# A change to a kernel

A Trainium2 kernel in raw Bass. Each change is traced through the code before it is run; then its result is given, and at the end why.

## The inputs

From the reference program:

~~~python
D_MODEL = 1024
BATCH = 1
SEQ = 256
DEPTH = 2
CTX_LEN = 256
GRID_W = 64
ROPE_BASE = 10000.0
NORM_EPS = 1e-6
LN_EPS = 1e-5
NEG_INF = -1e30
N_MOD = 9
FFN_RES = 0.5
D_FF = 2816
A_HEADS = 8
A_KV_HEADS = 2
A_HEAD_DIM = 64
A_WINDOW = 128
A_BLOCK = 128
B_CH = 512
B_KERNEL = 31
A_Q_W = A_HEADS * A_HEAD_DIM
A_KV_W = A_KV_HEADS * A_HEAD_DIM
AB_IN_W = A_Q_W + 2 * A_KV_W + 2 * B_CH
AB_OUT_W = A_Q_W + B_CH
C_HEADS = 8
C_Q_LORA = 256
C_KV_LORA = 256
C_NOPE = 128
C_ROPE = 64
C_V = 128
C_BLOCK = 128
kernel_name = "hybrid_prefix_dit_macaron_block"
_drawn_inputs = setup_inputs
def setup_inputs(seed: int = 0) -> dict:
    key = jax.random.key(seed)
    ks = jax.random.split(key, 32)
    f32 = jnp.float32
    n_even = (DEPTH + 1) // 2
    n_odd = DEPTH // 2
    def w(k, shape, fan_in, gain=1.0):
        return jax.random.normal(k, shape, f32) * (gain * fan_in ** -0.5)
    def ones_noise(k, shape):
        return 1.0 + 0.02 * jax.random.normal(k, shape, f32)
    def small(k, shape):
        return 0.02 * jax.random.normal(k, shape, f32)
    return {
        "x": jax.random.normal(ks[0], (BATCH, SEQ, D_MODEL), f32),
        "c": jax.random.normal(ks[1], (BATCH, D_MODEL), f32),
        "ctx": jax.random.normal(ks[2], (BATCH, CTX_LEN, D_MODEL), f32),
        "c_ctx": jax.random.normal(ks[3], (D_MODEL,), f32),
        "w_mod": w(ks[4], (DEPTH, D_MODEL, N_MOD * D_MODEL), D_MODEL, 0.5),
        "b_mod": small(ks[5], (DEPTH, N_MOD * D_MODEL)),
        "g_norm": ones_noise(ks[6], (DEPTH, 3, D_MODEL)),
        "ffn_w_in": w(ks[7], (DEPTH, 2, D_MODEL, 2 * D_FF), D_MODEL),
        "ffn_w_out": w(ks[8], (DEPTH, 2, D_FF, D_MODEL), D_FF),
        "ab_w_in": w(ks[9], (n_even, D_MODEL, AB_IN_W), D_MODEL),
        "a_sink": 0.5 * jax.random.normal(ks[10], (n_even, A_HEADS), f32),
        "b_w_dw": w(ks[11], (n_even, B_KERNEL, B_CH), B_KERNEL),
        "b_b_dw": small(ks[12], (n_even, B_CH)),
        "b_ln_g": ones_noise(ks[13], (n_even, B_CH)),
        "b_ln_b": small(ks[14], (n_even, B_CH)),
        "ab_w_out": w(ks[15], (n_even, AB_OUT_W, D_MODEL), AB_OUT_W),
        "c_w_dq": w(ks[16], (n_odd, D_MODEL, C_Q_LORA), D_MODEL),
        "c_g_q": ones_noise(ks[17], (n_odd, C_Q_LORA)),
        "c_w_uq": w(ks[18], (n_odd, C_Q_LORA, C_HEADS * (C_NOPE + C_ROPE)), C_Q_LORA),
        "c_w_dkv": w(ks[19], (n_odd, D_MODEL, C_KV_LORA + C_ROPE), D_MODEL),
        "c_g_kv": ones_noise(ks[20], (n_odd, C_KV_LORA)),
        "c_w_uk": w(ks[21], (n_odd, C_KV_LORA, C_HEADS * C_NOPE), C_KV_LORA),
        "c_w_uv": w(ks[22], (n_odd, C_KV_LORA, C_HEADS * C_V), C_KV_LORA),
        "c_w_o": w(ks[23], (n_odd, C_HEADS * C_V, D_MODEL), C_HEADS * C_V),
        "g_final": ones_noise(ks[24], (D_MODEL,)),
    }
def setup_inputs(seed=0):
    import zlib
    import numpy as np
    out = dict(_drawn_inputs(seed))
    spreads = {}
    factors = {'b_mod': 2.697,
     'g_norm': 8.0,
     'a_sink': 8.0,
     'b_b_dw': 28.725,
     'b_ln_g': 37.213,
     'b_ln_b': 41.964,
     'c_g_q': 8.0,
     'c_g_kv': 22.354,
     'g_final': 23.341}
    for name, (base, spread) in spreads.items():
        noise = np.random.default_rng([zlib.crc32(name.encode()), seed]).standard_normal(out[name].shape)
        drawn = base * np.exp(spread * noise) if base else spread * noise
        out[name] = __import__('jax').numpy.asarray(drawn.astype(out[name].dtype))
    for name, factor in factors.items():
        out[name] = (out[name] * factor).astype(out[name].dtype)
    return out
~~~

## The kernel

This version passes the check below. Parts that the changes do not touch are left out, as marked.

~~~python
from contextlib import ExitStack
import numpy as np
import concourse.bass as bass
from concourse import mybir
P = 128
D = 1024
DT = D // P
LAT, CTX = 256, 256
TOK = LAT + CTX
D_FF = 2816
GROUPS = (8, 8, 6)
SLAB = 2048
HALF = SLAB // 2
HEADS = 8
A_DIM, A_KV, B_CH, TAPS = 64, 2, 512, 31
CT = B_CH // P
PAD = TAPS // 2
NOPE, ROPE, C_V, LORA = 128, 64, 128, 256
N_MOD = 9
MODT = N_MOD * DT
GRID_W = 64
NORM_EPS, LN_EPS = 1e-6, 1e-5
NEG = -1e30
# ... lines 24 to 30 stand in the diff
N_SLABS = W_FFN3 + FFN_SLABS
FFN_W = (W_FFN0, W_FFN1, W_FFN2, W_FFN3)
FFN_STEPS = sum(GROUPS)
FFN_OUTS = 4 * len(GROUPS)
B_FFN = (0, FFN_OUTS + 4, 2 * FFN_OUTS + 4, 3 * FFN_OUTS + 8)
B_AB = FFN_OUTS
B_MLA = 3 * FFN_OUTS + 4
MOD_FIRST = 2 * DT
MOD_STEPS = FFN_SLABS - 4
MOD_PHASES = ((0, 1, 2, 3, 4), (0, 1, 2, 3, 4), (1,), ())
# ... lines 41 to 56 left out
V_G, V_BMOD, V_GF = 0, 48, 48 + 2 * MODT
V_BDW = V_GF + DT
# ... lines 59 to 63 left out
V_WDW = V_SINK + HEADS
N_VEC = V_WDW + CT * TAPS
C_ID, C_MASK, C_COS, C_SIN = 0, P, 3 * P, 3 * P + LAT
# ... lines 67 to 69 left out
def build(nc, tokens, cond, cond_cols, vecs, consts, wmod, wstream, out):
# ... lines 71 to 73 left out
    with ExitStack() as ctx:
        def sb(name, shape, dt=F32, where=ctx):
            return where.enter_context(nc.sbuf_tensor(name, shape, dt))
        def sem(name):
            return ctx.enter_context(nc.semaphore(name))
        xT = sb("xT", [P, DT, TOK])
        a_hi = sb("a_hi", [P, DT, TOK], F32R)
        a_lo = sb("a_lo", [P, DT, TOK], F32R)
        h_hi = sb("h_hi", [P, 8, TOK], F32R)
        h_lo = sb("h_lo", [P, 8, TOK], F32R)
        raw = sb("raw", [P, 2, SLAB])
        w_hi = sb("w_hi", [P, 2, SLAB], F32R)
        w_lo = sb("w_lo", [P, 2, SLAB], F32R)
# ... lines 87 to 99 left out
        rdiag = sb("rdiag", [P, 2, P])
# ... lines 101 to 104 left out
        vec = sb("vec", [P, N_VEC])
# ... lines 106 to 111 left out
        scale = sb("scale", [P, 6, 2, DT])
# ... lines 113 to 117 left out
        den = sb("den", [P, 32])
        esink = sb("esink", [P, 32])
        rinv = sb("rinv", [P, 32])
        rv = sb("rv", [P, 4])
        ri = sb("ri", [P, 4], I32)
# ... lines 123 to 128 stand in the diff
        with ExitStack() as first:
            mring = sb("mring", [P, 4, D], where=first)
            cb = sb("cb", [P, 2, D], where=first)
            unread = sb("unread", [P, D], mybir.dt.bfloat16, where=first)
# ... lines 133 to 139 stand in the diff
        l_lo = sb("l_lo", [P, 3, TOK], F32R)
        conv = spare[:].rearrange("p (c n) -> p c n", c=CT)
        ident = cst[:, C_ID:C_ID + P]
# ... lines 143 to 150 left out
        AB_PT = [(x[:, 0], x[:, 1]) for x in (ab_pt_hi, ab_pt_lo)]
# ... lines 152 to 154 left out
        ps = [ctx.enter_context(nc.psum_tensor(f"ps{i}", [P, 512], F32)) for i in range(8)]
        OUTB = 4
        S_BANK, PT_BANK, O_BANK, NORM_BANK = (1, 4, 5), (6, 7), (0, 3), 6
        AB_S_BANK, AB_O_BANK, LN_BANK = (0, 1), 2, 3
        GLU_BANKS = ((4, 5), (6, 7), (4, 5), (4, 5))
# ... lines 160 to 166 left out
        raw_loaded = [sem(f"raw_loaded{i}") for i in range(2)]
        hi_ready = sem("hi_ready")
        lo_ready = sem("lo_ready")
        slab_done = sem("slab_done")
# ... lines 171 to 192 left out
        hhi_ready = sem("hhi_ready")
# ... lines 194 to 201 stand in the diff
        tap_add = sem("tap_add")
        step_done = sem("step_done")
        turned_done = sem("turned_done")
        rinv_ready = sem("rinv_ready")
        spread_done = sem("spread_done")
        spread_copy = sem("spread_copy")
        o_scaled = sem("o_scaled")
# ... lines 209 to 211 left out
        piece_lo = sem("piece_lo")
# ... lines 213 to 230 left out
        lat_copy = sem("lat_copy")
# ... lines 232 to 252 stand in the diff
            return slice(v * LAT, (v + 1) * LAT)
        def one_part(hi, lo, i):
# ... lines 255 to 267 stand in the diff
                n_step += 1
                MLA_SIGNAL.append((step_done, n_step))
# ... lines 270 to 314 left out
        AB_UNITS = ab_units()
        MLA_UNITS = units([(h, ((qt, 0),)) for h in range(HEADS) for qt in range(2)])
        AB_PAIRS = len(AB_UNITS) // 2
# ... lines 318 to 326 stand in the diff
            n = TOK // len(qts)
            return [(qt, key0, i * n, n) for i, (qt, key0) in enumerate(qts)]
        def pt_unit(buf, e, qts):
# ... lines 330 to 405 left out
        def _(pool):
# ... lines 407 to 409 left out
            def split_lo(w, slot):
                pool.wait_ge(hi_ready, w + 1)
                pool.tensor_tensor(w_lo[:, slot], raw[:, slot], w_hi[:, slot].bitcast(F32),
                                   ALU.subtract).then_inc(lo_ready, 1)
            def add_taps(first, last):
                for n in range(first, last):
                    c, tap = add_tap(n)
                    if n == 0:
                        pool.wait_ge(tap_first, 1)
                    if n == TAPS - 1:
                        pool.wait_ge(tap_first, 2)
                    pool.wait_ge(tap_prod, n + 1)
                    if n >= 1:
                        pool.wait_ge(tap_add, n)
                    pool.tensor_tensor(conv[:, c], conv[:, c], tap_slot(n), ALU.add).then_inc(tap_add, 1)
            def out_low(p):
                n = P * len(AB_UNITS[2 * p][1])
                pool.wait_ge(ot_hi, p + 1)
# ... lines 428 to 437 stand in the diff
                    add_taps(at, at + ADDS_AT[i])
                    at += ADDS_AT[i]
                if i >= 8 and i % 2 == 0:
                    out_low((i - 8) // 2)
            pool.wait_ge(lo_ready, W_MLA + 2)
# ... lines 443 to 449 left out
        def _(act):
            def split_hi(w, slot, base, i=None):
                value = 16 * (base // 2 + 1)
                act.wait_ge(raw_loaded[slot], value if i is None else i * 16 + value)
                act.activation(w_hi[:, slot], raw[:, slot], ACT.Copy).then_inc(hi_ready, 1)
# ... lines 455 to 505 left out
            def ffn(s, nt, tail):
                w, f, b = FFN_W[s], s * FFN_STEPS, B_FFN[s]
                for g, size in enumerate(GROUPS):
# ... lines 509 to 522 stand in the diff
                        continue
                    with act.Fori(0, 3, 2) as i:
                        for j in range(2):
                            act.wait_ge(slab_done, i + (w + j + 1))
                            act.wait_ge(raw_loaded[(w + j) % 2], i * 8 + 16 * ((w + j + 2) // 2 + 1))
# ... lines 528 to 588 left out
            def tap_products(first, last):
                for n in range(first, last):
                    c, tap = add_tap(n)
                    if n >= 3:
                        act.wait_ge(tap_add, n - 2)
                    act.activation(tap_slot(n).rearrange("p (v n) -> p v n", v=2), ypad[:, c, :, tap:tap + LAT],
                                   ACT.Copy, scale=vec[:, V_WDW + c * TAPS + tap:V_WDW + c * TAPS + tap + 1]) \
                       .then_inc(tap_prod, 1)
            def first_product(c, tap, bias):
                act.wait_ge(glu_done, c + 1)
                dst, src = conv[:, c].rearrange("p (v n) -> p v n", v=2), ypad[:, c, :, tap:tap + LAT]
                col = vec[:, V_WDW + c * TAPS + tap:V_WDW + c * TAPS + tap + 1]
                if bias:
                    act.activation(dst, src, ACT.Identity, bias=vec[:, V_BDW + c:V_BDW + c + 1],
                                   scale=col).then_inc(tap_first, 1)
# ... lines 604 to 610 stand in the diff
            def ab_high(j):
                bank, tile, (s, value), turn = AB_PIECES[j]
                if turn:
                    act.wait_ge(turned_done, AB_TURN[j])
                else:
                    act.wait_ge(s, value)
                act.activation(h_hi[:, tile], ps[bank][:], ACT.Copy).then_inc(piece_hi, 1)
            act.wait_ge(slab_done, w + 1)
            act.activation(v_rows, ps[1][:], ACT.Copy).then_inc(v_copy, 1)
            split_hi(G0, G0 % 2, G0)
            ab_high(0)
            act.wait_ge(slab_done, w + 2)
            ab_high(1)
# ... lines 624 to 634 stand in the diff
                    n = P * len(units[2 * p][1])
                    r0 = spread_at(p)
                    act.wait_ge(spread_done, p + 1)
                    if p >= 2:
                        act.wait_ge(o_scaled, p - 1)
                    act.activation(rspread[:, p % 2, 0:n], ps[AB_O_BANK][:, r0:r0 + n], ACT.Copy).then_inc(spread_copy, 1)
                if i < len(units):
# ... lines 642 to 645 left out
                    for b, (_, _, c0, width) in enumerate(spans(qts)):
                        col = cols[b]
                        last = act.activation(probs[:, i % 3, c0:c0 + width], ps[AB_S_BANK[i % 2]][:, c0:c0 + width],
                                              ACT.Exp, bias=nmax[:, col:col + 1], scale=A_DIM ** -0.5,
                                              accum_out=den[:, col:col + 1])
                    last.then_inc(exp_done, 1)
# ... lines 652 to 657 stand in the diff
                    if e >= 4:
                        act.wait_ge(pv_done, e // 2 - 1)
                    act.activation(pt_unit(AB_PT[0], e, units[e][1]), pt_bank(e, units[e][1]),
                                   ACT.Copy).then_inc(pt_hi, 1)
                if i >= 7 and i % 2:
                    p = (i - 7) // 2
                    act.wait_ge(o_scaled, p + 1)
                    act.activation(ab_out(h_hi, p), onorm[:, p % 2, 0:P * len(units[2 * p][1])],
# ... lines 666 to 686 stand in the diff
                    at += ADDS_AT[i]
                if i in (LN_UNIT + 3, LN_UNIT + 4):
                    for c in (0, 1) if i == LN_UNIT + 3 else (2, 3):
# ... lines 690 to 692 left out
                        act.activation(sq[:, c % 2], conv[:, c], ACT.Square).then_inc(stat_sq, 1)
            def ln_emit(k):
                for dst in (full[:, k % 2], a_hi[:, 4 + k]):
                    last = act.activation(dst, xn[:, k % 2], ACT.Silu, bias=vec[:, V_LNB + k:V_LNB + k + 1],
# ... lines 697 to 703 stand in the diff
            for i, nt in ((0, LAT), (1, TOK)):
                act.wait_ge(slab_done, w + i + 1)
                for t in range(2):
                    dst = latent_copies[:, 0, t * LAT:(t + 1) * LAT] if i == 0 else latent_copies[:, 1 + t]
                    act.activation(dst, ps[2 * i + t][:, 0:nt], ACT.Copy).then_inc(lat_copy, 1)
# ... lines 709 to 741 left out
        def _(dve):
# ... lines 743 to 747 left out
            def mod_dot(slot, value, n):
                dve.wait_ge(mod_loaded[slot], value)
                dve.wait_ge(mod_first, n + 1)
                dve.tensor_tensor_reduce(unread[:], mring[:, slot], cb[:, 0], 1.0, 0.0,
                                         ALU.mult, ALU.add, stage[:, 0, slot:slot + 1]).then_inc(mod_first, 1)
                dve.tensor_tensor_reduce(mring[:, slot], mring[:, slot], cb[:, 1], 1.0, 0.0, ALU.mult, ALU.add,
                                         stage[:, 1, slot:slot + 1]).then_inc(mod_dots, 1)
# ... lines 755 to 903 left out
            def split_lo(w, slot, i=None):
                dve.wait_ge(hi_ready, w + 1 if i is None else i + (w + 1))
                dve.tensor_tensor(w_lo[:, slot], raw[:, slot], w_hi[:, slot].bitcast(F32),
                                  ALU.subtract).then_inc(lo_ready, 1)
            def ffn(s, nt, tail, n0=0, finals=()):
# ... lines 909 to 913 left out
                dve.wait_ge(lo_ready, w + 2)
                phase = 0
                for g, size in enumerate(GROUPS):
# ... lines 917 to 934 stand in the diff
                        n0 += 2 * size
                    phase += 1
                    w, f = w + size, f + size
                    if g < len(finals) and finals[g]:
                        dve.wait_ge(mod_cols, n0)
# ... lines 940 to 986 left out
            def dve_taps(first, last):
                for n in range(first, last):
                    c, tap = dve_tap(n)
                    sums, whole = tap_view(ps[LN_BANK][:]), tap_view(conv[:, c])
                    if n:
                        dve.wait_ge(conv_op, n)
                    if c == 3 and tap == OWN_TAPS:
                        dve.wait_ge(tap_add, CONV_ADDS)
                        dve.tensor_tensor(whole, sums, whole, ALU.add).then_inc(conv_op, 1)
                        continue
# ... lines 997 to 1003 stand in the diff
                        ins = dve.scalar_tensor_tensor(out=whole if tap == TAPS - 1 else sums, in0=x, scalar=col,
                                                       in1=sums, op0=ALU.mult, op1=ALU.add)
                    ins.then_inc(conv_op, 1)
# ... lines 1007 to 1015 left out
            def ab_low(j):
                bank, tile, _, _ = AB_PIECES[j]
                dve.wait_ge(piece_hi, j + 1)
                dve.tensor_tensor(h_lo[:, tile], ps[bank][:], h_hi[:, tile].bitcast(F32),
# ... lines 1020 to 1025 stand in the diff
            def attention(units, u0, factor, pt_hi_buf, pt_lo_buf, out_to):
                for i in range(len(units) + 6):
                    if i < len(units):
                        h, qts, at = units[i]
# ... lines 1030 to 1106 left out
            ab_low(2)
# ... lines 1108 to 1115 stand in the diff
                if i < len(units):
                    h, qts, cols = units[i]
# ... lines 1118 to 1125 left out
                if i == 0:
# ... lines 1127 to 1137 stand in the diff
                    e = i - 3
                    qts = units[e][1]
# ... lines 1140 to 1147 stand in the diff
                if i >= 2 and i % 2 == 0 and (i - 2) // 2 < AB_PAIRS:
                    p = (i - 2) // 2
                    b = pair_cols(p)
# ... lines 1151 to 1161 stand in the diff
                    dve.wait_ge(pv_done, p + 1)
# ... lines 1163 to 1169 left out
                    last.then_inc(o_scaled, 1)
                dve_taps(at, at + max(taps - 3, 0))
                at += max(taps - 3, 0)
# ... lines 1173 to 1178 stand in the diff
                if i in (LN_UNIT + 2, LN_UNIT + 3):
                    dve.wait_ge(ln_mean, 1)
                    for c in (0, 1) if i == LN_UNIT + 2 else (2, 3):
                        dve.scalar_tensor_tensor(out=conv[:, c], in0=ps[LN_BANK][:], scalar=-1.0 / B_CH,
                                                 in1=conv[:, c], op0=ALU.mult, op1=ALU.add).then_inc(ln_cent, 1)
# ... lines 1184 to 1190 left out
                    dve.tensor_tensor(ss[:, 0], ss[:, 0], ss[:, 1], ALU.add).then_inc(stat_add, 1)
# ... lines 1192 to 1199 stand in the diff
            dve.wait_ge(mod_cols, 2 * MODT)
# ... lines 1201 to 1227 left out
        def _(pe):
# ... lines 1229 to 1488 left out
            pe.wait_ge(act_const, 2)
# ... lines 1490 to 1521 stand in the diff
                    h, qts, _ = units[i]
                    if i == 0:
                        pe.wait_ge(piece_lo, 3)
# ... lines 1525 to 1529 left out
                    for qt, key0, c0, width in spans(qts):
                        parts = ab_chunks(h, qt, key0)
                        for n, (lhs, rhs) in enumerate(parts):
                            last = pe.matmul(bank[:, c0:c0 + width], lhs, rhs, start=n == 0, stop=n == len(parts) - 1,
                                             skip_group_check=True)
                        if qt < 2:
                            m0 = P * (1 - qt)
# ... lines 1537 to 1561 stand in the diff
                    pe.wait_ge(exp_done, e + 1)
                    if e == 0:
                        pe.wait_ge(glu_done, 2)
                    if e >= 2:
                        pe.wait_ge(pt_lo, e - 1)
                    for _, _, c0, width in spans(qts):
                        b = c0 // width
                        for k in range(width // P):
                            c = (k * len(qts) + b) * P
# ... lines 1571 to 1576 stand in the diff
                    n = len(qts) * P
# ... lines 1578 to 1600 left out
            def ab_operand(k, c):
# ... lines 1602 to 1608 stand in the diff
            head("mla", w)
            pe.wait_ge(stat_ready, 1)
            token_colsum(NORM_BANK, ss[:, 0], LAT)
            pe.wait_ge(lo_ready, w + 3)
# ... lines 1613 to 1691 left out
def _ffn_slabs(w_in, w_out):
    n = D_FF // P
    gate_up = _tiles(w_in, DT, P).reshape(2, n, P, HALF)
    w_out = _tiles(w_out, n, P)
    slabs, at = [], 0
    for size in GROUPS:
        slabs.append(gate_up[:, at:at + size].transpose(1, 2, 0, 3).reshape(size, P, SLAB))
        part = w_out[:, :, at:at + size].reshape(4, 2, P, size * P).transpose(0, 2, 1, 3).reshape(4, P, 2 * size * P)
        if part.shape[2] < SLAB:
            part = np.concatenate([part, np.zeros((4, P, SLAB - part.shape[2]), part.dtype)], axis=2)
        slabs.append(part)
        at += size
    return slabs
# ... lines 1705 to 1711 stand in the diff
                               ab_w_out[aq:]], axis=0)
# ... lines 1713 to 1720 stand in the diff
    kr = np.concatenate([c_w_dkv[:, LORA:], c_w_dkv[:, LORA:]], axis=1)
    kr = _tiles(kr, DT, P).reshape(P, HALF)
    mla = [_pairs(c_w_dq, DT), _pairs(c_w_dkv[:, :LORA], DT),
           np.concatenate([kr, uq[:, :HALF]], axis=1)[None], uq[:, HALF:][None],
# ... lines 1725 to 1731 stand in the diff
def _columns(a):
    return a.reshape(-1, P).T
# ... lines 1734 to 1738 left out
    half = ROPE // 2
    inv = (np.float32(10000.0) ** (-np.arange(0, half, 2, dtype=np.float32) / np.float32(half))).astype(np.float32)
    row = (t // GRID_W).astype(np.float32)[:, None] * inv
    col = (t % GRID_W).astype(np.float32)[:, None] * inv
# ... lines 1743 to 1747 left out
    return np.ascontiguousarray(c, dtype=np.float32)
def kernel(x, c, ctx, c_ctx, w_mod, b_mod, g_norm, ffn_w_in, ffn_w_out, ab_w_in, a_sink, b_w_dw, b_b_dw,
# ... lines 1750 to 1753 left out
     ab_w_out, c_w_dq, c_g_q, c_w_uq, c_w_dkv, c_g_kv, c_w_uk, c_w_uv, c_w_o, g_final) = (
        np.asarray(a) for a in (x, c, ctx, c_ctx, w_mod, b_mod, g_norm, ffn_w_in, ffn_w_out, ab_w_in, a_sink, b_w_dw,
                                b_b_dw, b_ln_g, b_ln_b, ab_w_out, c_w_dq, c_g_q, c_w_uq, c_w_dkv, c_g_kv, c_w_uk,
                                c_w_uv, c_w_o, g_final))
    tokens = np.concatenate([x[0], ctx[0]], axis=0).T.reshape(DT, P, TOK).transpose(1, 0, 2)
    taps = b_w_dw[0].reshape(TAPS, CT, P).transpose(2, 1, 0).reshape(P, CT * TAPS)
# ... lines 1760 to 1762 left out
    arrays = {
# ... lines 1764 to 1768 left out
# ... lines 1769 to 1779 stand in the diff
# ... lines 1780 to 1782 left out
~~~

## The check

Each version is built for the chip and then run in the instruction-level simulator with its race detector on. The run must end, and the outputs must be finite and agree with the reference within bounds. A version can fail by a data race, a semaphore race, a deadlock, NaN or inf, wrong values, a read of memory that it has not written, or a refusal by the build. The simulator fills memory that was never written with NaN and refuses most reads of bytes that still belong to an earlier tile.

## Change 1, to the kernel above

~~~diff
--- before.py
+++ after.py
@@ -24,7 +24,7 @@
 FFN_SLABS = sum(g + 4 for g in GROUPS)
 W_FFN0 = 0
 W_AB = W_FFN0 + FFN_SLABS
-W_FFN1 = W_AB + 7 + 4
+W_FFN1 = W_AB + 9 + 4
 W_FFN2 = W_FFN1 + FFN_SLABS
 W_MLA = W_FFN2 + FFN_SLABS
 W_FFN3 = W_MLA + 6 + 4
@@ -123,6 +123,8 @@
         ry = sb("ry", [P, 4])
         hv = sb("hv", [P, 4])
         rt = sb("rt", [P, 4])
+        y_hi = sb("y_hi", [P, 2, LAT + 2 * PAD], F32R)
+        y_lo = sb("y_lo", [P, 2, LAT + 2 * PAD], F32R)
         with ExitStack() as turned:
             ab_pt_hi = sb("ab_pt_hi", [P, 2, 2, TOK], F32R, where=turned)
             ab_pt_lo = sb("ab_pt_lo", [P, 2, 2, TOK], F32R, where=turned)
@@ -133,7 +135,6 @@
             ypad = sb("ypad", [P, CT, 2, LAT + 2 * PAD], where=first)
             rspread = sb("rspread", [P, 2, LAT], where=first)
             onorm = sb("onorm", [P, 2, LAT], where=first)
-            rwide = sb("rwide", [P, 2, P], where=first)
         q_hi = sb("q_hi", [P, 7, TOK], F32R)
         q_lo = sb("q_lo", [P, 7, TOK], F32R)
         l_hi = sb("l_hi", [P, 3, TOK], F32R)
@@ -194,8 +195,12 @@
         hid_ready = sem("hid_ready")
         tile0_done = sem("tile0_done")
         out_free = [sem(f"out_free{i}") for i in range(2)]
+        gate_done = sem("gate_done")
         glu_sig = sem("glu_sig")
         glu_done = sem("glu_done")
+        y_hi_ready = sem("y_hi_ready")
+        y_lo_ready = sem("y_lo_ready")
+        conv_copy = sem("conv_copy")
         conv_op = sem("conv_op")
         tap_first = sem("tap_first")
         tap_prod = sem("tap_prod")
@@ -232,21 +237,20 @@
         y_ready = sem("y_ready")
         kr_zeros = sem("kr_zeros")
         stored = sem("stored")
-        OWN_TAPS = 16
+        OWN_TAPS = 12
         CONV_ADDS = 2 * (TAPS - 1) - OWN_TAPS
-        DVE_TAPS = 2 * TAPS + OWN_TAPS + 1
-        G0, G1, G2, Q23, G3 = (W_AB + 2 + n for n in range(5))
+        DVE_TAPS = TAPS + OWN_TAPS + 1
+        G0, G1, G2, G3, CA, Q23, CB = (W_AB + 2 + n for n in range(7))
         GLU_SLAB = (G0, G1, G2, G3)
-        SLAB_AT = {0: G2, 5: Q23, 10: G3}
-        TAPS_FIRST = 9
-        TAPS_AT = (4, 4, 4, 4, 3, 3, 4, 4, 4, 3, 4, 4, 4, 4, 0, 4, 4, 4, 4, 1)
-        ADDS_AT = (0, 3, 3, 3, 0, 3, 3, 3, 3, 3, 3, 3, 0, 0, 0, 3, 3, 3, 3, 2)
-        assert TAPS_FIRST + sum(TAPS_AT) == DVE_TAPS and sum(ADDS_AT) == CONV_ADDS
-        POOL_SLABS = {4: G3, 9: W_AB + 7, 14: W_AB + 8}
+        TAPS_AT = (2, 3, 4, 4, 3, 4, 4, 4, 3, 2, 1, 4, 4, 2)
+        ADDS_FIRST = 10
+        ADDS_AT = (3, 3, 3, 3, 1, 3, 3, 1, 0, 3, 3, 3, 3, 2, 2, 2)
+        assert sum(TAPS_AT) == DVE_TAPS and ADDS_FIRST + sum(ADDS_AT) == CONV_ADDS
+        POOL_SLABS = {4: CA, 8: Q23, 14: CB, 16: W_AB + 9, 20: W_AB + 10}
         def dve_tap(n):
-            return (0, n) if n < TAPS else (2, n - TAPS) if n < 2 * TAPS else (3, n - 2 * TAPS)
+            return (1, n) if n < TAPS else (3, n - TAPS)
         def add_tap(n):
-            return (1, n + 1) if n < TAPS - 1 else (3, n - (TAPS - 1) + OWN_TAPS + 1)
+            return (0, n + 1) if n < TAPS - 1 else (3, n - (TAPS - 1) + OWN_TAPS + 1)
         def tap_slot(n):
             return (ss[:, 0], ss[:, 1], tap_buf[:])[n % 3]
         def half(v):
@@ -255,13 +259,13 @@
             return [(slice(0, P), hi[:, i])], [(slice(0, P), hi[:, i], lo[:, i])]
         AB_PIECES = [(0, 4, (slab_done, W_AB + 1), True), (1, 5, (step_done, 1), False)]
         AB_PIECES += [(2 + t, t, (slab_done, W_AB + 2), True) for t in range(2)]
-        AB_PIECES += [(2 + t, t, (slab_done, Q23 + 1), True) for t in range(2, 4)]
+        AB_PIECES += [(4, 2, (step_done, 2), True), (4, 3, (slab_done, Q23 + 1), True)]
         N_AB = len(AB_PIECES)
         AB_TURN = (1, None, 2, 3, 4, 5)
         MLA_STEPS = [[("kr", 0)], [("q", 0), ("q", 1)], [("q", 2), ("q", 3)], [("q", 4), ("q", 5)]]
         MLA_STEPS += [[("kn", 2 * i), ("kn", 2 * i + 1)] for i in range(4)]
         MLA_STEPS += [[("v", 2 * i), ("v", 2 * i + 1)] for i in range(4)]
-        MLA_SIGNAL, n_step = [], 1
+        MLA_SIGNAL, n_step = [], 2
         for i in range(len(MLA_STEPS)):
             ends = {1: W_MLA + 3, 3: W_MLA + 4, 7: W_MLA + 5, 11: W_MLA + 6}.get(i)
             if ends is None:
@@ -318,9 +322,6 @@
         LN_UNIT = 20
         def spread_at(p):
             return 2 * P if len(AB_UNITS[2 * p][1]) == 1 else 0
-        def rinv_wide(p):
-            buf = (rdiag, rwide)[p % 2]
-            return buf[:, 0:len(AB_UNITS[2 * p][1])].rearrange("p b (u n) -> p b u n", u=2)
         def pair_cols(p):
             return slice(AB_UNITS[2 * p][2][0], AB_UNITS[2 * p + 1][2][-1] + 1)
         def spans(qts):
@@ -428,10 +429,15 @@
                 pool.tensor_tensor(ab_out(h_lo, p), onorm[:, p % 2, 0:n], ab_out(h_hi, p).bitcast(F32),
                                    ALU.subtract).then_inc(ot_lo, 1)
             pool.wait_ge(lo_ready, W_AB + 2)
-            for w in (G0, G1, G2, Q23):
+            for w in (G0, G1, G2):
                 split_lo(w, w % 2)
-            at = 0
+            add_taps(0, ADDS_FIRST)
+            split_lo(G3, G3 % 2)
+            at = ADDS_FIRST
             for i in range(len(AB_UNITS) + 7):
+                if i == 5:
+                    pool.wait_ge(y_hi_ready, 1)
+                    pool.tensor_tensor(y_lo[:], ypad[:, 2], y_hi[:].bitcast(F32), ALU.subtract).then_inc(y_lo_ready, 1)
                 if i in POOL_SLABS:
                     split_lo(POOL_SLABS[i], POOL_SLABS[i] % 2)
                 if i < len(ADDS_AT):
@@ -509,14 +515,14 @@
                     with act.Fori(0, size - 1, 2) as i:
                         for j in range(2):
                             act.wait_ge(slab_done, i + (w + j + 1))
-                            act.wait_ge(raw_loaded[(w + j) % 2], i * 8 + 16 * ((w + j + 2) // 2 + 1))
-                            act.activation(w_hi[:, (w + j) % 2], raw[:, (w + j) % 2],
-                                           ACT.Copy).then_inc(hi_ready, 1)
                             act.activation(sil[:, (f + j) % 2, 0:nt], ps[2 * ((f + j) % 2)][:, 0:nt],
                                            ACT.Silu).then_inc(sil_ready, 1)
                             act.wait_ge(pair_free, i + (f + j + 3))
                             act.activation(h_hi[:, ds(i + j, 1), 0:nt].rearrange("p a n -> p (a n)"),
                                            prod[:, (f + j) % 2, 0:nt], ACT.Copy).then_inc(hhi_ready, 1)
+                            act.wait_ge(raw_loaded[(w + j) % 2], i * 8 + 16 * ((w + j + 2) // 2 + 1))
+                            act.activation(w_hi[:, (w + j) % 2], raw[:, (w + j) % 2],
+                                           ACT.Copy).then_inc(hi_ready, 1)
                     w, f = w + size, f + size
                     if g == len(GROUPS) - 1:
                         tail(w, b)
@@ -604,7 +610,7 @@
                 else:
                     act.activation(dst, src, ACT.Copy, scale=col).then_inc(tap_first, 1)
             def glu_tanh(c):
-                act.wait_ge(slab_done, GLU_SLAB[c] + 1)
+                act.wait_ge(gate_done, c + 1)
                 if c:
                     act.wait_ge(glu_done, c)
                 act.activation(tanh_half, ps[GLU_BANKS[c][1]][:], ACT.Tanh, scale=0.5).then_inc(glu_sig, 1)
@@ -624,11 +630,14 @@
             ab_high(2)
             split_hi(G1, G1 % 2, G1)
             ab_high(3)
+            glu_tanh(0)
             act.wait_ge(slab_done, G0 + 1)
             split_hi(G2, G2 % 2, G2)
-            glu_tanh(0)
+            first_product(0, 0, True)
+            tap_products(0, ADDS_FIRST)
+            glu_tanh(1)
             units = AB_UNITS
-            at = 0
+            at = ADDS_FIRST
             for i in range(len(units) + 6):
                 if i >= 5 and i % 2 and (i - 5) // 2 < AB_PAIRS:
                     p = (i - 5) // 2
@@ -652,6 +661,9 @@
                     sink_cols = slice(cols[0], cols[-1] + 1, 2)
                     act.activation(esink[:, sink_cols], nmax[:, sink_cols], ACT.Exp,
                                    bias=vec[:, V_SINK + h:V_SINK + h + 1]).then_inc(sink_done, 1)
+                if i == 8:
+                    act.wait_ge(slab_done, G3 + 1)
+                    split_hi(Q23, Q23 % 2, Q23)
                 if 2 <= i < len(units) + 2:
                     e = i - 2
                     act.wait_ge(pt_done, e + 1)
@@ -666,21 +678,33 @@
                                    ACT.Copy).then_inc(ot_hi, 1)
                 if i == 0:
                     act.wait_ge(slab_done, G1 + 1)
-                    split_hi(Q23, Q23 % 2, Q23)
-                    glu_tanh(1)
-                if i == 1:
-                    first_product(1, 0, True)
+                    split_hi(G3, G3 % 2, G3)
+                if i == 2:
+                    glu_tanh(2)
                 if i == 4:
-                    glu_tanh(2)
-                    split_hi(G3, G3 % 2, G3)
+                    act.wait_ge(slab_done, G2 + 1)
+                    split_hi(CA, CA % 2, CA)
+                if i == 6:
+                    glu_tanh(3)
+                if i == 5:
+                    act.wait_ge(glu_done, 3)
+                    act.activation(y_hi[:], ypad[:, 2], ACT.Copy).then_inc(y_hi_ready, 1)
+                if i == 11:
+                    act.wait_ge(step_done, 2)
+                    ab_high(4)
+                if i == 14:
+                    act.wait_ge(slab_done, CA + 1)
+                    split_hi(CB, CB % 2, CB)
+                if i == 16:
+                    act.wait_ge(slab_done, Q23 + 1)
+                    split_hi(W_AB + 9, (W_AB + 9) % 2, W_AB + 9)
+                    ab_high(5)
+                if i == 20:
+                    act.wait_ge(slab_done, CB + 1)
+                    act.activation(conv[:, 2], ps[5][:], ACT.Identity, bias=vec[:, V_BDW + 2:V_BDW + 3],
+                                   scale=0.5).then_inc(conv_copy, 1)
+                    split_hi(W_AB + 10, (W_AB + 10) % 2, W_AB + 10)
                 if i == 9:
-                    act.wait_ge(slab_done, Q23 + 1)
-                    split_hi(W_AB + 7, (W_AB + 7) % 2, W_AB + 7)
-                    ab_high(4)
-                    ab_high(5)
-                if i == 14:
-                    glu_tanh(3)
-                    split_hi(W_AB + 8, (W_AB + 8) % 2, W_AB + 8)
                     first_product(3, OWN_TAPS, False)
                 if i < len(ADDS_AT):
                     tap_products(at, at + ADDS_AT[i])
@@ -697,7 +721,7 @@
                                           scale=vec[:, V_LNG + k:V_LNG + k + 1])
                 last.then_inc(nhi_ready, 1)
             norm_apply("ln", CT, ln_emit)
-            both_tail("ffn1", W_AB + 7, B_AB)
+            both_tail("ffn1", W_AB + 9, B_AB)
             ffn(1, TOK, lambda w, b: both_tail("ffn2", w, b))
             ffn(2, TOK, lambda w, b: both_tail("mla", w, b))
             w = W_MLA
@@ -917,18 +941,18 @@
                     with dve.Fori(0, size - 1, 2) as i:
                         for j in range(2):
                             slot = (f + j) % 2
-                            if phase in mods:
-                                mod_dot(2 * j, i * 8 + 16 * (n0 // 4 + 1), i * 2 + (n0 + 2 * j))
-                            split_lo(w + j + 2, (w + j) % 2, i)
                             dve.wait_ge(sil_ready, i + (f + j + 1))
                             dve.tensor_tensor(prod[:, slot, 0:nt], sil[:, slot, 0:nt], ps[2 * slot + 1][:, 0:nt],
                                               ALU.mult).then_inc(pair_free, 1)
                             if phase in mods:
-                                mod_dot(2 * j + 1, i * 8 + 16 * (n0 // 4 + 1), i * 2 + (n0 + 2 * j + 1))
+                                mod_dot(2 * j, i * 8 + 16 * (n0 // 4 + 1), i * 2 + (n0 + 2 * j))
                             dve.wait_ge(hhi_ready, i + (f + j + 1))
                             hi = h_hi[:, ds(i + j, 1), 0:nt].rearrange("p a n -> p (a n)").bitcast(F32)
                             lo = h_lo[:, ds(i + j, 1), 0:nt].rearrange("p a n -> p (a n)")
                             dve.tensor_tensor(lo, prod[:, slot, 0:nt], hi, ALU.subtract).then_inc(hid_ready, 1)
+                            split_lo(w + j + 2, (w + j) % 2, i)
+                            if phase in mods:
+                                mod_dot(2 * j + 1, i * 8 + 16 * (n0 // 4 + 1), i * 2 + (n0 + 2 * j + 1))
                         if phase in mods:
                             mod_store(i * 2 + n0, i * 2 + (n0 + 4))
                     if phase in mods:
@@ -997,7 +1021,7 @@
                     x, col = ypad[:, c, :, tap:tap + LAT], vec[:, V_WDW + c * TAPS + tap:V_WDW + c * TAPS + tap + 1]
                     if tap == 0:
                         dve.wait_ge(glu_done, c + 1)
-                        if c == 0:
+                        if c == 1:
                             dve.wait_ge(piece_lo, 4)
                         ins = dve.tensor_scalar(sums, x, col, vec[:, V_BDW + c:V_BDW + c + 1], ALU.mult, ALU.add)
                     else:
@@ -1020,6 +1044,7 @@
                                   ALU.subtract).then_inc(piece_lo, 1)
             def glu(c):
                 dve.wait_ge(glu_sig, c + 1)
+                dve.wait_ge(slab_done, GLU_SLAB[c] + 1)
                 dve.scalar_tensor_tensor(out=ypad[:, c, :, PAD:PAD + LAT], in0=tap_view(tanh_half), scalar=1.0,
                                          in1=tap_view(ps[GLU_BANKS[c][0]][:]), op0=ALU.add,
                                          op1=ALU.mult).then_inc(glu_done, 1)
@@ -1108,8 +1133,7 @@
             ab_turn(3)
             glu(0)
             ab_low(3)
-            at = TAPS_FIRST
-            dve_taps(0, at)
+            at = 0
             units = AB_UNITS
             for i in range(len(units) + 5):
                 taps = TAPS_AT[i] if i < len(TAPS_AT) else 0
@@ -1127,11 +1151,12 @@
                     glu(1)
                 if i == 4:
                     glu(2)
-                if i == 9:
+                if i == 8:
+                    glu(3)
+                if i == 11:
                     ab_turn(4)
+                if i == 16:
                     ab_turn(5)
-                if i == 14:
-                    glu(3)
                 dve_taps(at, at + min(taps, 1))
                 at += min(taps, 1)
                 if 3 <= i < len(units) + 3:
@@ -1140,8 +1165,9 @@
                     dve.wait_ge(pt_hi, e + 1)
                     dve.tensor_tensor(pt_unit(AB_PT[1], e, qts), pt_bank(e, qts),
                                       pt_unit(AB_PT[0], e, qts).bitcast(F32), ALU.subtract).then_inc(pt_lo, 1)
-                if i == 9:
+                if i == 11:
                     ab_low(4)
+                if i == 16:
                     ab_low(5)
                 dve_taps(at, at + max(min(taps - 1, 2), 0))
                 at += max(min(taps - 1, 2), 0)
@@ -1151,11 +1177,7 @@
                     dve.wait_ge(exp_done, 2 * p + 2)
                     dve.wait_ge(sink_done, 2 * p + 2)
                     link(dve.tensor_tensor(den[:, b], den[:, b], esink[:, b], ALU.add))
-                    if p >= 2:
-                        dve.wait_ge(spread_done, p - 1)
-                    dve.reciprocal(rinv_wide(p).rearrange("p b u n -> p (b u) n"),
-                                   den[:, b].unsqueeze(2).to_broadcast([P, 2 * len(units[2 * p][1]), A_DIM])) \
-                       .then_inc(rinv_ready, 1)
+                    dve.reciprocal(rinv[:, b], den[:, b]).then_inc(rinv_ready, 1)
                 if i >= 6 and i % 2 == 0:
                     p = (i - 6) // 2
                     n = P * len(units[2 * p][1])
@@ -1173,6 +1195,7 @@
                 if i == LN_UNIT:
                     dve.wait_ge(conv_op, DVE_TAPS)
                     dve.wait_ge(tap_add, CONV_ADDS)
+                    dve.wait_ge(conv_copy, 1)
                     link(dve.tensor_tensor(ss[:, 0], conv[:, 0], conv[:, 1], ALU.add))
                     link(dve.tensor_tensor(ss[:, 1], conv[:, 2], conv[:, 3], ALU.add))
                     dve.tensor_tensor(ss[:, 0], ss[:, 0], ss[:, 1], ALU.add).then_inc(ln_sum, 1)
@@ -1192,8 +1215,8 @@
                 if i == LN_UNIT + 6:
                     rsqrt(CALL["ln"], ps[LN_BANK][:, 0:4], 0, 1.0 / B_CH, LN_EPS)
             norm_apply("ln", LN_BANK, CT, TOK, lambda k: conv[:, k], lambda k: a_hi[:, 4 + k], lambda k: a_lo[:, 4 + k])
-            dve.wait_ge(lo_ready, W_AB + 9)
-            both_tail(1, "ffn1", W_AB + 7, B_AB)
+            dve.wait_ge(lo_ready, W_AB + 11)
+            both_tail(1, "ffn1", W_AB + 9, B_AB)
             n0 = ffn(1, TOK, lambda s, w, b: both_tail(s, "ffn2", w, b), n0, ((), (1, 0), (1, 1)))
             n0 = ffn(2, TOK, lambda s, w, b: both_tail(s, "mla", w, b), n0)
             assert n0 == 2 * MODT
@@ -1490,32 +1513,82 @@
             ffn(0, "ffn0", TOK, ffn_tail("ab"))
             w = W_AB
             head("ab", w)
-            def slab_products(slab, banks, first, last):
-                order = [(part, t, k) for part in ((0, 1), (2,)) for t in range(2) for k in range(DT)]
-                order = [(p, t, k) for part, t, k in order for p in part]
-                for n in range(first, last):
-                    part, t, k = order[n]
-                    if n == 0:
+            def slab_products(c, first, last):
+                slab = GLU_SLAB[c]
+                order = [(t, part, k) for t in (1, 0) for part in range(3) for k in range(DT)]
+                for t, part, k in order[first:last]:
+                    if (part, k) == (0, 0):
                         pe.wait_ge(hi_ready, slab + 1)
-                    if n == 4 * DT:
+                        if c >= 2:
+                            pe.wait_ge(glu_sig if t else glu_done, c if c == 3 else 1)
+                    if (part, k) == (2, 0):
                         pe.wait_ge(lo_ready, slab + 1)
                     lhs, rhs = (w_lo if part == 2 else w_hi), (a_lo if part == 1 else a_hi)
                     c0 = t * HALF + k * P
-                    ins = pe.matmul(ps[banks[t]][:], lhs[:, slab % 2, c0:c0 + P], rhs[:, k], start=part == 0 and k == 0,
+                    ins = pe.matmul(ps[GLU_BANKS[c][t]][:], lhs[:, slab % 2, c0:c0 + P], rhs[:, k],
+                                    start=part == 0 and k == 0, stop=part == 2 and k == DT - 1,
+                                    skip_group_check=True)
+                    if (part, k) == (2, DT - 1):
+                        ins.then_inc(gate_done if t else slab_done, 1)
+            def query_products(t, first, last):
+                order = [(part, k) for part in (0, 1, 2) for k in range(DT)]
+                for part, k in order[first:last]:
+                    if (part, k) == (0, 0) and t == 0:
+                        pe.wait_ge(hi_ready, Q23 + 1)
+                    if (part, k) == (2, 0) and t == 0:
+                        pe.wait_ge(lo_ready, Q23 + 1)
+                    lhs, rhs = (w_lo if part == 2 else w_hi), (a_lo if part == 1 else a_hi)
+                    c0 = t * HALF + k * P
+                    ins = pe.matmul(ps[4][:], lhs[:, Q23 % 2, c0:c0 + P], rhs[:, k], start=part == 0 and k == 0,
                                     stop=part == 2 and k == DT - 1, skip_group_check=True)
-                    if n == 6 * DT - 1:
+                    if (part, k) == (2, DT - 1):
+                        ins.then_inc(slab_done if t else step_done, 1)
+            def conv_products(slab, tap0, tap1, first, last):
+                order = [(part, tap) for part in (0, 1, 2) for tap in range(tap0, tap1)]
+                for part, tap in order[first:last]:
+                    if (part, tap) == (0, tap0):
+                        pe.wait_ge(hi_ready, slab + 1)
+                    if (part, tap) == (2, tap0):
+                        pe.wait_ge(lo_ready, slab + 1)
+                    lhs, rhs = (w_lo if part == 2 else w_hi), (y_lo if part == 1 else y_hi)
+                    c0 = (tap - tap0) * P
+                    ins = pe.matmul(ps[5][:].rearrange("p (v n) -> p v n", v=2), lhs[:, slab % 2, c0:c0 + P],
+                                    rhs[:, :, tap:tap + LAT], start=part == 0 and tap == 0,
+                                    stop=part == 2 and tap == TAPS - 1, skip_group_check=True)
+                    if (part, tap) == (2, tap1 - 1):
                         ins.then_inc(slab_done, 1)
             pe.wait_ge(v_copy, 1)
             for kt in range(4):
                 last = pe.transpose(ps[1][:, kt * P:(kt + 1) * P], v_rows[:, kt * P:(kt + 1) * P], ident)
             last.then_inc(step_done, 1)
-            slab_products(G0, GLU_BANKS[0], 0, 6 * DT)
-            slab_products(G1, GLU_BANKS[1], 0, 6 * DT)
+            slab_products(0, 0, 6 * DT)
+            slab_products(1, 0, 6 * DT)
             def ab_chunks(h, qt, k0):
                 r = slice(A_DIM * (h // 4), A_DIM * (h // 4 + 1))
                 hi, lo = [x[r, h % 4, qt * P:(qt + 1) * P] for x in (h_hi, h_lo)]
                 k_hi, k_lo = h_hi[r, 4, k0:TOK], h_lo[r, 4, k0:TOK]
                 return [(lo, k_hi), (hi, k_lo), (hi, k_hi)]
+            def projections(n):
+                i, first = n // 2, 6 * (n % 2)
+                if i < 8:
+                    slab_products(2 + i // 4, 12 * (i % 4) + first, 12 * (i % 4) + first + 6)
+                elif i in (9, 10):
+                    if n == 18:
+                        pe.wait_ge(glu_done, 4)
+                    query_products(0, 12 * (i - 9) + first, 12 * (i - 9) + first + 6)
+                elif i < 14:
+                    if n == 16:
+                        pe.wait_ge(glu_sig, 4)
+                        pe.wait_ge(y_hi_ready, 1)
+                        pe.wait_ge(y_lo_ready, 1)
+                    at = 12 * max(i - 10, 0) + first
+                    conv_products(CA, 0, 16, at, at + 6)
+                elif i < 16:
+                    if n == 28:
+                        pe.wait_ge(piece_lo, 5)
+                    query_products(1, 12 * (i - 14) + first, 12 * (i - 14) + first + 6)
+                elif i < 20:
+                    conv_products(CB, 16, TAPS, 12 * (i - 16) + first, 12 * (i - 16) + first + 6)
             units = AB_UNITS
             for i in range(len(units) + 4):
                 if i < len(units):
@@ -1537,25 +1610,7 @@
                             last = pe.matmul(bank[:, m0:m0 + P], ident_r[:], mask_r[:, qt], start=False, stop=True,
                                              skip_group_check=True)
                     last.then_inc(scores_done, 1)
-                if i >= 5 and i % 2:
-                    p = (i - 5) // 2
-                    pe.wait_ge(rinv_ready, p + 1)
-                    if p >= 1:
-                        pe.wait_ge(o_scaled, p)
-                    cols = (rdiag, rwide)[p % 2]
-                    for b in range(len(units[2 * p][1])):
-                        c0 = spread_at(p) + b * P
-                        last = pe.matmul(ps[AB_O_BANK][:, c0:c0 + P], cols[:, b], ident, start=True, stop=True)
-                    last.then_inc(spread_done, 1)
-                for first, slab in SLAB_AT.items():
-                    if first <= i < first + 4:
-                        if i == 0:
-                            pe.wait_ge(glu_done, 1)
-                        if i == 5:
-                            pe.wait_ge(glu_done, 3)
-                        if i == 10:
-                            pe.wait_ge(piece_lo, N_AB)
-                        slab_products(slab, (4, 5), 12 * (i - first), 12 * (i - first + 1))
+                projections(2 * i)
                 if 2 <= i < len(units) + 2:
                     e = i - 2
                     qts = units[e][1]
@@ -1571,6 +1626,20 @@
                             last = pe.transpose(ps[PT_BANK[e % 2]][:, c:c + P],
                                                 probs[:, e % 3, c0 + k * P:c0 + (k + 1) * P], ident)
                     last.then_inc(pt_done, 1)
+                if i >= 5 and i % 2:
+                    p = (i - 5) // 2
+                    pe.wait_ge(rinv_ready, p + 1)
+                    if p >= 1:
+                        pe.wait_ge(o_scaled, p)
+                    for b in range(len(units[2 * p][1])):
+                        c0 = spread_at(p) + b * P
+                        for u in range(2):
+                            col = units[2 * p + u][2][b]
+                            last = pe.matmul(ps[AB_O_BANK][A_DIM * u:A_DIM * (u + 1), c0:c0 + P],
+                                             rinv[:, col:col + 1].to_broadcast([P, A_DIM]), ident,
+                                             start=True, stop=True, skip_group_check=True)
+                    last.then_inc(spread_done, 1)
+                projections(2 * i + 1)
                 if i >= 5 and i % 2:
                     p = (i - 5) // 2
                     qts = units[2 * p][1]
@@ -1602,7 +1671,7 @@
                 if k < LATE:
                     return h_hi[:, O_TILE[k], c], h_lo[:, O_TILE[k], c]
                 return a_hi[:, k, c], a_lo[:, k, c]
-            both_tail("ffn1", B_AB, W_AB + 7, DT, ab_operand, ab_inputs)
+            both_tail("ffn1", B_AB, W_AB + 9, DT, ab_operand, ab_inputs)
             ffn(1, "ffn1", TOK, ffn_tail("ffn2"))
             ffn(2, "ffn2", TOK, ffn_tail("mla"))
             w = W_MLA
@@ -1705,7 +1774,7 @@
 def _pairs(w, rows):
     t = _tiles(w, rows, P)
     return t.reshape(t.shape[0] // 2, 2, P, rows * P).transpose(0, 2, 1, 3).reshape(-1, P, 2 * rows * P)
-def _stream(ffn_w_in, ffn_w_out, ab_w_in, ab_w_out, c_w_dq, c_w_uq, c_w_dkv, c_w_uk, c_w_uv, c_w_o):
+def _stream(ffn_w_in, ffn_w_out, ab_w_in, w_dw, ab_w_out, c_w_dq, c_w_uq, c_w_dkv, c_w_uk, c_w_uv, c_w_o):
     aq, akv = HEADS * A_DIM, A_KV * A_DIM
     wq = ab_w_in[:, :aq].reshape(D, 2, 4, A_DIM).transpose(0, 2, 1, 3).reshape(D, aq)
     ab_w_out = np.concatenate([ab_w_out[:aq].reshape(2, 4, A_DIM, D).transpose(1, 0, 2, 3).reshape(aq, D),
@@ -1713,8 +1782,11 @@
     wa, wg = ab_w_in[:, aq + 2 * akv:aq + 2 * akv + B_CH], ab_w_in[:, aq + 2 * akv + B_CH:]
     wconv = np.concatenate([wa.reshape(D, CT, 1, P), wg.reshape(D, CT, 1, P)], axis=2).reshape(D, 2 * B_CH)
     half, glu = aq // 2, 2 * P
-    wab = np.concatenate([ab_w_in[:, aq:aq + 2 * akv], wq[:, :half], wconv[:, :3 * glu], wq[:, half:],
-                          wconv[:, 3 * glu:]], axis=1)
+    wab = np.concatenate([ab_w_in[:, aq:aq + 2 * akv], wq[:, :half], wconv], axis=1)
+    taps = np.zeros((P, 2 * SLAB), np.float32).reshape(P, 2 * SLAB // P, P)
+    taps[np.arange(P), :TAPS, np.arange(P)] = w_dw[:, 2 * P:3 * P].T
+    taps = taps.reshape(P, 2, SLAB).transpose(1, 0, 2)
+    ab = [_pairs(wab, DT), taps[:1], _pairs(wq[:, half:], DT), taps[1:], _pairs(ab_w_out, DT)]
     uq = c_w_uq.reshape(LORA, HEADS, NOPE + ROPE)
     uq = np.concatenate([uq[:, :, :NOPE].reshape(LORA, -1), uq[:, :, NOPE:].reshape(LORA, -1)], axis=1)
     uq = _tiles(uq, 2, P).transpose(1, 0, 2, 3).reshape(P, 3 * HALF)
@@ -1725,7 +1797,7 @@
            _tiles(c_w_uk, 2, P).transpose(1, 0, 2, 3).reshape(1, P, SLAB),
            c_w_uv.reshape(2, P, D).transpose(1, 0, 2).reshape(1, P, SLAB),
            _pairs(c_w_o, DT)]
-    slabs = (_ffn_slabs(ffn_w_in[0, 0], ffn_w_out[0, 0]) + [_pairs(wab, DT), _pairs(ab_w_out, DT)]
+    slabs = (_ffn_slabs(ffn_w_in[0, 0], ffn_w_out[0, 0]) + ab
              + _ffn_slabs(ffn_w_in[0, 1], ffn_w_out[0, 1]) + _ffn_slabs(ffn_w_in[1, 0], ffn_w_out[1, 0])
              + mla + _ffn_slabs(ffn_w_in[1, 1], ffn_w_out[1, 1]))
     return np.concatenate(slabs, axis=0)
@@ -1769,11 +1841,11 @@
         "wmod": np.concatenate([w_mod[0][:, :MOD_FIRST * P].reshape(2, 4, P, 2, DT, P).transpose(4, 0, 2, 1, 3, 5)
                                 .reshape(MOD_FIRST, P, D),
                                 w_mod.transpose(0, 2, 1).reshape(2 * MODT, P, D)[MOD_FIRST:]], axis=0),
-        "wstream": _stream(ffn_w_in, ffn_w_out, ab_w_in[0], ab_w_out[0], c_w_dq[0], c_w_uq[0], c_w_dkv[0], c_w_uk[0],
+        "wstream": _stream(ffn_w_in, ffn_w_out, ab_w_in[0], b_w_dw[0], ab_w_out[0], c_w_dq[0], c_w_uq[0], c_w_dkv[0], c_w_uk[0],
                            c_w_uv[0], c_w_o[0]),
     }
     arrays = {k: np.ascontiguousarray(a) for k, a in arrays.items()}
-    nc = bacc.Bacc("TRN2", target_bir_lowering=False, num_devices=1)
+    nc = bacc.Bacc("TRN2", target_bir_lowering=False, num_devices=1, dynamic_dma_scratch_size=8192)
     args = [nc.dram_tensor(k, a.shape, mybir.dt.from_np(a.dtype), kind="ExternalInput").ap()
             for k, a in arrays.items()]
     out = nc.dram_tensor("out", [P, DT, LAT], mybir.dt.float32, kind="ExternalOutput").ap()
~~~

### Trace

1. Hunks in order.
- `W_FFN1 = W_AB + 9 + 4`: two more weight slabs.
- New SBUF `y_hi`, `y_lo`; `rwide` goes.
- New semaphores `gate_done`, `y_hi_ready`, `y_lo_ready`, `conv_copy`.
- `OWN_TAPS` 16→12; new slab order G0,G1,G2,G3,CA,Q23,CB; new `TAPS_AT`, `ADDS_FIRST`, `ADDS_AT`, `POOL_SLABS`, `dve_tap`, `add_tap`.
- `AB_PIECES` 4 and 5 move to bank 4; `n_step` starts at 2.
- `rinv_wide` goes. Pool: early adds, the `y_lo` split.
- ACT and DVE `ffn` bodies reordered. `glu_tanh` waits on `gate_done`; `glu` waits on `slab_done`.
- ACT unit loop gains splits, `y_hi`, the `conv[:, 2]` copy. DVE: `glu(3)`, turns and lows move; `rinv` is a plain reciprocal.
- PE: `slab_products`, `query_products`, `conv_products`, `projections`, and a broadcast spread.
- Host: `_stream` gets `w_dw`; `dynamic_dma_scratch_size=8192`.

2. Do the slabs on the host match the indices? `wab` has 256+256+1024 = 1536 columns, 12 tiles, 6 slabs: W_AB+0 to +5. Then `taps[:1]` at +6 = CA, `wq[:, half:]` at +7 = Q23, `taps[1:]` at +8 = CB, and `ab_w_out` takes 4 from +9. That is 13, matching the constant. W_FFN1 moves 45→47, so its parity is kept. The tap matrix is diagonal per tap over channels 256..383, which is channel tile 2, and 16 taps of 128 columns fill one slab. These agree.

3. Space: `y_hi` and `y_lo` take 2·286·4 = 2288 bytes each, 4576 together. The Trainium skill puts the descriptor scratch at 16 KiB per partition; the new argument asks for 8 KiB. The full total cannot be formed from printed lines, but growth is below what is asked back.

4. Are weight slots overwritten early? ACT splits G2 after `slab_done` G0+1, G3 after G1+1, CA after G2+1, Q23 after G3+1, CB after CA+1, W_AB+9 after Q23+1, W_AB+10 after CB+1. PE completes them in that order: CA in unit 13, Q23 in unit 15, CB in unit 19. Pool's low splits wait on `hi_ready`, so they inherit those waits.

5. Banks 4 and 5. G2's gate waits `glu_sig` 1 and its value half `glu_done` 1; G3 waits 3 and 3. CA's first product waits `glu_sig` 4, and the query at n=18 waits `glu_done` 4. The second query waits `piece_lo` 5, after the low of piece 4 has read bank 4. The conv group stays alone in bank 5, and its start touches only that bank. All reuse is guarded.

6. `projections` counts: n=16,17 give conv steps 0..11; units 9 and 10 give 24 query steps; units 11..13 give conv 12..47, exactly 3·16. Units 16..19 give 48 slots for CB's 45 steps; the slice simply ends. `y_lo` comes from Pool i=5, `y_hi` from ACT i=5 after `glu_done` 3.

7. The spread: `rinv[:, col:col + 1].to_broadcast([P, A_DIM])` against `ident` writes partitions 0..63 and 64..127 of bank 2. Its start partitions are 0 and 64, both among the tile starts the Trainium skill lists for column tiles. Each unit's columns of `rinv` are separate, so the removed `spread_done` wait on the alternating buffers is no longer needed for reuse.

8. The `ffn` reorder: ACT's split still follows `wait_ge(slab_done, i + (w + j + 1))`, so the slot's last reader is finished. DVE's low split still waits `hi_ready`. Only the position changes; neither engine waits for work placed after its own wait.

9. Tap totals. `TAPS_AT` sums to 44 = 31+12+1, and 10 plus `sum(ADDS_AT)` = 10+38 = 48 = 60−12. Channel 1 ends at cumulative 31 after i=8; channel 3 starts at i=9, after `glu(3)` at i=8. Do the two schedules also meet in time?

10. DVE cumulative counts: 2, 5, 9, 13, 16, 20, 24, 28, 31, 33, 34, 38, 42, 44. At i=13 the entry is 2: the first call issues n=42, the second n=43. `dve_tap(43)` is (3, 12), and tap 12 equals `OWN_TAPS`, so it runs `dve.wait_ge(tap_add, CONV_ADDS)`, a wait for 48, inside i=13.

11. Who reaches 48? ACT's and Pool's cumulative counts: after i=12, 10+32 = 42; after i=13, 44; after i=14, 46; after i=15, 48. The last add is Pool's n=47, which waits `tap_prod` 48. ACT issues that product in `tap_products(46, 48)` at i=15. Can ACT get there while DVE stands in i=13?

12. ACT at i=15, ahead of its `tap_products`, runs the `i >= 7 and i % 2` block: p = (15−7)//2 = 4, `act.wait_ge(o_scaled, p + 1)`, a wait for 5. DVE increments `o_scaled` once per even i from 6: i=6 gives 1, 8 gives 2, 10 gives 3, 12 gives 4, 14 gives 5. The fifth increment lies behind the DVE wait in i=13.

13. So DVE i=13 waits for the 48th add, Pool waits for the 48th product, ACT waits for `o_scaled` 5, and that increment belongs to DVE i=14. Could another queue break the circle? Only Pool increments `tap_add` in the printed code, each add waits its own `tap_prod`, and `o_scaled` is incremented by DVE alone. The Trainium skill states that ScalarE and VectorE queues are strict FIFO, so a later instruction cannot slip past. The hidden `exp` waits of ACT units 14 and 15 may block sooner, but are not needed for this circle.

14. Did the older tables have this shape? There the combine was the last tap at i=19 and the last product at ACT i=19, whose `o_scaled` value 7 came from DVE i=18. That met in time. The new `TAPS_AT` ends at index 13 while `ADDS_AT` runs to index 15, and the two asserts check only sums.

15. Remaining places. `step_done` gains one increment, and `n_step = 2` shifts the later targets. `conv[:, 2]` is summed after `wait_ge(conv_copy, 1)`, with the same 0.5 that undoes the tanh form; the scaling of the vector taps is in left-out lines. No competing fault appears in printed lines.

16. Weighing: the riskier-looking banks, slots and new buffers close on their waits. The circle of steps 10 to 13 needs no particular timing and is met midway through the attention units on every schedule. The forecast is a hang, with the vector queue stopped in unit 13.

Verdict before the run: it deadlocks (chance of passing: 4 in 100).

### Result

The version deadlocked.

~~~text
DeadlockException: Deadlock detected!
simulate(): machine quiescent with 15 timeline(s) still parked — deadlock:
  Core 0: PL waits for ACT, ACT waits for DVE, DVE waits for PL.
  The program has branches, so an instruction said to be still to come may never run.
  Core 0: PL is stuck at I-530 (TensorTensor, kernel.py:413): hi_ready (Sem109) is 42 and must be >= 43. ACT I-1158 (Activation, kernel.py:460) would add 1, but comes 6 instructions after I-1150, where ACT is stuck; 56 more instructions would add to it.
  Core 0: ACT is stuck at I-1150 (EventSemaphore, just before kernel.py:657): nmax_ready (Sem163) is 14 and must be >= 15. DVE I-3621 (TensorScalarPtr, kernel.py:1146) would add 1, but comes 2 instructions after I-3618, where DVE is stuck; 25 more instructions would add to it.
  Core 0: DVE is stuck at I-3618 (TensorTensor, kernel.py:1019): tap_add (Sem151) is 44 and must be >= 48. 
~~~

## Trying a fix

Steps 10 to 13 found it: DVE holds `tap_add` 44 of 48 in i=13. Step 13's earlier stop is ACT at `nmax_ready` 14 of 15, leaving Pool at `hi_ready` 42 of 43. Repair: only the combine, n=43, moves past ACT i=15, to i=16.

~~~diff
--- before.py
+++ after.py
@@ -243,5 +243,5 @@
         G0, G1, G2, G3, CA, Q23, CB = (W_AB + 2 + n for n in range(7))
         GLU_SLAB = (G0, G1, G2, G3)
-        TAPS_AT = (2, 3, 4, 4, 3, 4, 4, 4, 3, 2, 1, 4, 4, 2)
+        TAPS_AT = (2, 3, 4, 4, 3, 4, 4, 4, 3, 2, 1, 4, 4, 1, 0, 0, 1)
         ADDS_FIRST = 10
         ADDS_AT = (3, 3, 3, 3, 1, 3, 3, 1, 0, 3, 3, 3, 3, 2, 2, 2)
~~~

The sum stays 44. Before the combine at i=16, DVE has issued its units 14 and 15, so `nmax_ready` reaches 16 and `o_scaled` 5; ACT i=15 can then issue products 46 and 47, and Pool adds them. `LN_UNIT` 20 comes later. The risk is a second fault in units 14 to 27 or the tails, such as the untested second query piece or the CB products; the printed waits there close. Chance of passing: 82 in 100.

The patched version passed the check.

The pass confirms that the stop in unit 13 is gone, and the check found no second fault behind it; the patched version was not run on a chip. The patch cures the fault. It gives up the combine's place in unit 13, now nearer to `LN_UNIT`. By the printed order its call in i=15 would also close; finishing `ADDS_AT` by unit 13 is another possible repair. Neither was tried.

## Why change 1 failed

A wait must not stand, on its own in-order queue, ahead of an instruction that its increments depend on. The rule comes from the code and the message. The Trainium skill's PSUM page calls the ScalarE, VectorE and GpSimdE queues strict FIFO, so a chip would hang too; not run. Before the change, the combine and the last product shared unit 19, and that product needed nothing behind the combine.

The trace in hindsight. The forecast was right. Steps 10 and 11 decided it, and their counts 42, 44, 46 and 48 recount.

Step 13 names a later link than the one met: "Pool waits for the 48th product, ACT waits for `o_scaled` 5". In the run both engines stopped in unit 14, Pool at its split of CB and ACT at the exponentials. The `o_scaled` circle of step 12 is real in the code, but ACT never reached unit 15. Step 13 did allow that hidden `exp` waits "may block sooner"; the result settles that doubt.

Step 3 left the space total open; the build accepted it. Step 15 left the tap scaling to unprinted lines; the patched version shows no value fault there. Step 14's "two asserts" are one `assert` that joins two sums; its point that only sums are checked stands. No second fault was named, and the patched version showed none.

To carry over. When per-unit work tables of several in-order engines are retimed, run their cumulative counts side by side, find the unit that finishes the counted work, and check that nothing on the way to that work needs an instruction behind the wait. A wait in an earlier unit than the work, as here, is the sign to look closely; in the same unit, as unit 19 was in the starting kernel, it closes when the work needs nothing behind the wait. Asserts on the sums do not show this.
